# A change to a kernel

A Trainium2 kernel in raw Bass. Each change is traced through the code before it is run; then its result is given, and at the end why.

## The inputs

From the reference program:

~~~python
D_MODEL = 2048
BATCH = 1
SEQ = 256
DEPTH = 2
DEC_BATCH = 8
DEC_SEQ = 8
PAST_LEN = 2048
PAGE_SIZE = 128
N_META = 16
EPS = 1e-6
MLSTM_HEADS = 4
MLSTM_DV = D_MODEL // MLSTM_HEADS
MLSTM_DK = MLSTM_DV // 2
MLSTM_CHUNK = 64
QK_WIDTH = MLSTM_HEADS * MLSTM_DK
V_WIDTH = MLSTM_HEADS * MLSTM_DV
MLSTM_IN_WIDTH = 2 * QK_WIDTH + 2 * V_WIDTH + 2 * MLSTM_HEADS
POOL_WINDOWS = (2, 4, 8, 16)
POOL_GROUPS = len(POOL_WINDOWS)
POOL_GROUP_DIM = D_MODEL // POOL_GROUPS
POOL_PAD = max(POOL_WINDOWS) - 1
D_FF = (8 * D_MODEL // 3 + 127) // 128 * 128
CONV_WIDTH = 3
CONV_PAD = CONV_WIDTH - 1
N_MLSTM_LAYERS = (DEPTH + 1) // 2
N_POOL_LAYERS = DEPTH // 2
kernel_name = 'mlstm_pool_hybrid_decode_step'
~~~

The reference program's inputs, by name, type and shape:

~~~text
x_prompt: float32 [1, 256, 2048]
x_sample: float32 [8, 8, 2048]
state_mlstm_C: float32 [1, 8, 4, 256, 512]
state_mlstm_n: float32 [1, 8, 4, 256]
state_mlstm_m: float32 [1, 8, 4]
state_pool: float32 [1, 8, 15, 2048]
state_ffn_conv: float32 [2, 8, 2, 5504]
meta_tokens: float32 [16, 2048]
norm_mix: float32 [2, 2048]
norm_ffn: float32 [2, 2048]
norm_final: float32 [2048]
w_mlstm_in: float32 [1, 2048, 6152]
b_mlstm_gate: float32 [1, 8]
g_mlstm_out: float32 [1, 2048]
w_mlstm_out: float32 [1, 2048, 2048]
w_pool: float32 [1, 4, 512, 512]
pool_scale: float32 [1, 2048]
w_up: float32 [2, 2048, 11008]
conv_w: float32 [2, 3, 5504]
conv_b: float32 [2, 5504]
w_down: float32 [2, 5504, 2048]
~~~

## The kernel

This version passes the check below. Parts that the changes do not touch are left out, as marked.

~~~python
from contextlib import ExitStack
import concourse.bass as bass
from concourse import mybir
F32 = mybir.dt.float32
F32R = mybir.dt.float32r
ALU = mybir.AluOpType
ACT = mybir.ActivationFunctionType
P = 128
D = 2048
KT = D // P
META, SEQ = 16, 256
NP = META + SEQ
NB, NS = 8, 8
T = NP + NB * NS
H, DK, DV = 4, 256, 512
QK_W = H * DK
V_W = H * DV
EPS = 1e-6
F = 5504
FT = F // P
TOK = [(0, 128), (128, 128), (256, T - 256)]
TL = TOK[2][1]
PADW = 15
CW = 512
SLOTS = 4
X0, X1, X2, XW = 0, NP, NP + NP - 128, NP + NP - 128 + TL
SEQW = PADW + NS
UW = PADW + NP + NB * SEQW
GW = 2 + NP + NB * (2 + NS)
BIG = -1.0e38
C_HEAD = 3 * (KT // 2) + 4 * 2
C_FFN0 = H * C_HEAD
PASS_T = 8
N_PASS = FT // PASS_T
C_PASS = 4 * (KT // 2) + 4 * (PASS_T // 2)
TAIL_T = FT - N_PASS * PASS_T
C_TAIL = 2 * (KT // 2) + 4 * 2
C_POOL = C_FFN0 + N_PASS * C_PASS + C_TAIL
C_FFN1 = C_POOL + 4 * 2
HB = 2 * N_PASS + 1
C_END = C_FFN1 + N_PASS * C_PASS + C_TAIL
E_HEAD = 12 + 16
E_FFN0 = H * E_HEAD
E_PASS = 16 + 16
E_TAIL = 2 * TAIL_T + 16
E_POOL = E_FFN0 + N_PASS * E_PASS + E_TAIL
E_FFN1 = E_POOL + 16
E_END = E_FFN1 + N_PASS * E_PASS + E_TAIL
G0 = [0, META - 2]
A0 = [0, META]
class Chain:
    def __init__(self, eng, sem):
        self.eng, self.sem, self.base, self.n = eng, sem, 0, 0
    def __call__(self, ins):
        ins.then_inc(self.sem, 1)
        self.n += 1
        self.eng.wait_ge(self.sem, self.base + self.n)
    def mark(self, ins):
        ins.then_inc(self.sem, 1)
        self.n += 1
    def sync(self):
        self.eng.wait_ge(self.sem, self.base + self.n)
def wait_apart(eng, passed, semaphore, value):
    eng.wait_ge(semaphore, value)
    eng.sem_inc(passed, 1)
def program(nc, I, O):
    with ExitStack() as ctx:
        def sb(name, shape, dt=F32):
            return ctx.enter_context(nc.sbuf_tensor(name, shape, dt))
        def sem(name):
            return ctx.enter_context(nc.semaphore(name))
        bank = [ctx.enter_context(nc.psum_tensor(f"bank{i}", [P, 512], F32)) for i in range(8)]
        SA, SB = bank[0:4], bank[4:8]
        YB = [SA[2], SA[3], SA[0], SA[1]] + SB
        x = sb("x", [P, KT, T])
        xh = sb("xh", [P, KT, T], F32R)
        xl = sb("xl", [P, KT, T], F32R)
# ... lines 78 to 109 left out
        AREA = 15700
        area = sb("area", [P, AREA])
        def view(at, n, parts=P):
            assert at + n <= AREA
            return area[0:parts, at:at + n]
# ... lines 115 to 121 left out
        X = view(6528, XW)
# ... lines 123 to 127 left out
        WI = view(9216, NB * NS)
# ... lines 129 to 145 left out
        E = view(0, 4 * GW).rearrange("p (f t) -> p f t", t=GW)
# ... lines 147 to 155 left out
        U = view(7668, KT * UW).rearrange("p (f t) -> p f t", t=UW)
        Wa, Wb = (view(at, 2 * UW).rearrange("p (f t) -> p f t", t=UW) for at in (1920, 6644))
        PD = view(4224, 4 * T).rearrange("p (f t) -> p f t", t=T)
# ... lines 159 to 163 left out
        def seqs(ap, pad=0):
            return ap.rearrange("p (b s) -> p b s", s=NS + pad)[:, :, pad:]
# ... lines 166 to 174 left out
        st_sq, st_squ = sem("square_ready"), sem("square_used")
        xh_done, xl_done = sem("xh_done"), sem("xl_done")
        ssq_ready, rms_mm, rt_ready, r_ready = sem("ssq_ready"), sem("rms_mm"), sem("rt_ready"), sem("r_ready")
        wgg_ready, gates_mm = sem("wgg_ready"), sem("gates_mm")
# ... lines 179 to 190 left out
        cp_ready, cst_ready, cst_stored = sem("cp_ready"), sem("cst_ready"), sem("cst_stored")
        n_ready, n_read, nst_step = sem("n_ready"), sem("n_read"), sem("n_new")
        ss_done, z_ready, z_sqrt, hn_ready = sem("ss_done"), sem("z_ready"), sem("z_sqrt"), sem("hn_ready")
        ht_ready, hf_ready, hh_ready, hl_ready = sem("ht_ready"), sem("hf_ready"), sem("hh_ready"), sem("hl_ready")
        hb_landed = [sem(f"hb_landed{s}") for s in range(2)]
        hist_mm, hist_read, tail_mm, tail_read = sem("hist_mm"), sem("hist_read"), sem("tail_mm"), sem("tail_read")
        tail_stored = [sem(f"tail_stored{s}") for s in range(2)]
        tap0_ready, taps_ready, silu_ready = sem("tap0_ready"), sem("taps_ready"), sem("silu_ready")
        gx_ready, u_pads, u_ready = sem("gx_ready"), sem("u_pads"), sem("u_ready")
        in_pool, ph_mm, ph_read, pd_ready = sem("in_pool"), sem("ph_mm"), sem("ph_read"), sem("pd_ready")
        last_ready, hrow_ready = sem("last_ready"), sem("hrow_ready")
        pt_mm, pt_read = sem("pt_mm"), sem("pt_read")
        y_ready, y_mm, no_mm, no_read = sem("y_ready"), sem("y_mm"), sem("no_mm"), sem("no_read")
        y_read = [sem("y_read_scalar"), sem("y_read_vector")]
        stored, pool_stored = sem("stored"), sem("pool_stored")
        block = ctx.enter_context(nc.Block())
        w_in = I["w_mlstm_in"][0].rearrange("(k p) n -> p k n", p=P)
        w_out = I["w_mlstm_out"][0].rearrange("(k p) n -> p k n", p=P)
        w_pool = [I["w_pool"][0, g].rearrange("(k p) n -> p k n", p=P) for g in range(4)]
# ... lines 210 to 212 left out
        def _(sp):
            def chunk(c, k, parts):
                s = k % SLOTS
                if not (isinstance(c, int) and c + k < SLOTS):
                    sp.wait_ge(lo_done, c + (k - SLOTS + 1))
                for to, src in parts:
                    sp.dma_start(to(w_raw[:, s]), src).then_inc(raw_landed[s], 16)
            def by_row(w, k0, c0, n=CW):
                return [(lambda r, j=j: r[:, j, 0:n], w[:, bass.ds(k0 + j, 1), bass.ds(c0, n)].rearrange("p a n -> p (a n)"))
                        for j in range(2)]
            def one_row(w, k0, c0):
                return [(lambda r, j=j: r[:, 0, j * 256:j * 256 + 256],
                         w[:, bass.ds(k0, 1), bass.ds(c0 + j * 256, 256)].rearrange("p a n -> p (a n)"))
                        for j in range(2)]
# ... lines 227 to 250 left out
            def c_load(h, b):
                if not (isinstance(h, int) and h == 0 and b < 4):
                    sp.wait_ge(c_stored[b % 4], 32 * h + 16 * (b // 4))
                src = I["state_mlstm_C"][0, b].rearrange("h (k p) v -> p (h k) v", p=P)
                sp.dma_start(Cr[:, b % 4], src[:, bass.ds(2 * h, 2), :]).then_inc(c_landed[b % 4], 16)
            def head(h, c):
                for k in range(KT // 2):
                    chunk(c, k, [(lambda r, j=j: r[:, :, j * DK:(j + 1) * DK],
                                  w_in[:, 2 * k:2 * k + 2, bass.ds(j * QK_W + h * DK, DK)]) for j in range(2)])
                for blk in range(2):
                    if blk == 1:
                        if isinstance(h, int) and h == 0:
                            sp.wait_ge(gcol_mm, 1)
                        for b in range(4):
                            c_load(h, b)
                    for k in range(KT // 2):
                        chunk(c, 8 + 8 * blk + k, by_row(w_in, 2 * k, 2 * QK_W + blk * V_W + h * DV))
                for n in range(4):
                    for k in range(2):
                        chunk(c, 24 + 2 * n + k, by_row(w_out, h * 4 + 2 * k, n * CW))
                dst = O["C_sample"][0]
                for b in range(NB):
                    sp.wait_ge(c_updated, NB * h + b + 1)
                    sp.dma_start(dst[b].rearrange("h (k p) v -> p (h k) v", p=P)[:, bass.ds(2 * h, 2), :],
                                 Cr[:, b % 4]).then_inc(c_stored[b % 4], 16)
                    if 1 <= b <= 4:
                        c_load(h, b - 1 + 4)
            def ffn(i, c, j, nq, nt):
                def histories():
                    for q in range(nq):
                        if not isinstance(j, int) or j:
                            sp.wait_ge(hist_mm, i * HB + 2 * j + q - 1)
                        elif i == 0:
                            sp.wait_ge(hl_ready, 4 * H)
                        else:
                            sp.wait_ge(hist_mm, HB)
                        sp.dma_start(hb[:, q, 0:nt * P],
                                     I["state_ffn_conv"][i].rearrange("b r f -> (b r) f")[:, bass.ds((j * 8 + 4 * q) * P, nt * P)]
                                     ).then_inc(hb_landed[q], 16)
                k0 = 0
                for q in range(nq):
                    for a in range(2):
                        for k in range(KT // 2):
                            if (q, a, k) == (0, 0, SLOTS):
                                histories()
                            chunk(c, k0 + k, by_row(w_up[i], 2 * k, a * F + (j * 8 + 4 * q) * P, nt * P))
                        k0 += KT // 2
                kd = nq * nt
                for n in range(4):
                    if n == 2 and i == 0 and nt < 4:
                        sp.wait_ge(hl_ready, 4 * H + FT)
                        sp.dma_start(pbuf, I["state_pool"][0].rearrange("b r d -> (b r) d")).then_inc(in_pool, 16)
                    for k in range(0, kd, 2):
                        f = by_row if k + 1 < kd else one_row
                        chunk(c, k0, f(w_down[i], j * 8 + k, n * CW))
                        k0 += 1
# ... lines 307 to 339 left out
        def _(pe):
            def split_products(out, kt, s, j, m, xhk, xlk, first, last):
                wh, wl = w_hi[:, s, j, m:m + P], w_lo[:, s, j, m:m + P]
                pe.matmul(out, wh, xhk, start=first, stop=False)
                pe.matmul(out, wh, xlk, start=False, stop=False)
                return pe.matmul(out, wl, xhk, start=False, stop=last)
            def gemm(banks, c, k0, nkt, nt, xhi, xlo, c0, free=None, guard=None, fresh=None, amid=None):
                for i in range((nkt + 1) // 2):
                    if amid and i in amid:
                        amid[i]()
                    s = (k0 + i) % SLOTS
                    pe.wait_ge(lo_done, c + (k0 + i + 1))
                    if fresh:
                        fresh(2 * i)
                    for t in range(nt):
                        if i == 0 and free:
                            free(t)
                        if i == 0 and guard and t in guard:
                            pe.wait_ge(*guard[t])
                        for j in range(min(2, nkt - 2 * i)):
                            kt = 2 * i + j
                            mm_ = split_products(banks[t][:, c0:T], kt, s, j, t * P, xhi[:, kt, c0:T], xlo[:, kt, c0:T],
                                                 kt == 0, kt == nkt - 1)
                    mm_.then_inc(chunk_used, 1)
            def after(e):
                return lambda t: pe.wait_ge(evac, e + (t + 1))
            pe.wait_ge(consts, 1)
            for s, (t0, n) in enumerate(TOK):
# ... lines 368 to 396 left out
            def sum_squares(out, k):
                pe.wait_ge(ssq_ready, k)
                pe.matmul(out, ones[:, :], acc[:, :], start=True, stop=True).then_inc(rms_mm, 1)
            def head(h, c, e):
                first = isinstance(h, int)
                pe.wait_ge(xl_done, KT)
                def stabilisers():
                    if first:
                        pe.wait_ge(rows_ready, 1)
                        for s, (t0, n) in enumerate(TOK):
                            pe.transpose(SB[2][0:n, s * 8:s * 8 + 4], row[8][0:H, t0:t0 + n], ident[0:H, 0:H])
                            m_ = pe.transpose(SB[2][0:n, s * 8 + 4:s * 8 + 8], mtrow[:, t0:t0 + n], ident[0:H, 0:H])
                        m_.then_inc(gcol_mm, 1)
                    else:
                        pe.wait_ge(evac, e)
                    pe.wait_ge(mrow_ready, h + 1)
                    pe.matmul(SB[3][:, 0:T], ones[0:H, :], mm[:, :], start=True, stop=True).then_inc(mb_ready, 1)
# ... lines 414 to 419 left out
                def scores():
                    pe.wait_ge(evac, e + 4)
                    for s, (x0, t0, t1, n) in enumerate(((X0, 0, NP, P), (X1, P, NP, P), (X2, 2 * P, T, TL))):
                        for k in range(2):
                            m_ = pe.matmul(SA[0][0:n, x0:x0 + t1 - t0], qk[:, 2 + k, s * P:s * P + n], qk[:, k, t0:t1],
                                           start=(k == 0), stop=(k == 1))
                    m_.then_inc(s_ready, 1)
                    for k in range(2):
                        for s, (t0, n) in enumerate(TOK):
                            m_ = pe.transpose(SA[1 + k][0:n, s * P:(s + 1) * P], qk[:, 2 + k, t0:t0 + n], ident[:, :])
                    m_.then_inc(kt_ready, 1)
                def values():
                    pe.wait_ge(evac, e + 8)
                    pe.wait_ge(ps_ready, h + 1)
                    pe.wait_ge(ktok_ready, h + 1)
                    for f in range(4):
                        for s, (t0, n) in enumerate(TOK):
                            m_ = pe.transpose(SA[f][0:n, s * P:(s + 1) * P], v[:, f, t0:t0 + n], ident[:, :])
                        m_.then_inc(vt_ready, 1)
                gemm(SB, c, 8, KT, 4, xh, xl, 0, free=None if first else after(e - 4), guard=guard, amid={2: scores})
                gemm(SB, c, 16, KT, 4, xh, xl, 0, free=after(e + 4), amid={3: values})
                pe.wait_ge(vtok_v, h + 1)
                pe.wait_ge(vtok_a, h + 1)
# ... lines 443 to 479 left out
                def prompt_state(k):
                    pe.wait_ge(wkp_ready, h + 1)
                    pe.wait_ge(ss_done, 3 * h + 3)
                    pe.wait_ge(hn_ready, 3 * h + k + 1)
                    for s, (t0, n) in enumerate(TOK):
                        m_ = pe.matmul(SA[k][:, :], wkp[0:n, s, k * P:(k + 1) * P], vtok[0:n, s, :],
                                       start=(s == 0), stop=(s == 2))
                    m_.then_inc(cp_ready, 1)
# ... lines 488 to 500 left out
                    m_ = pe.matmul(out[:, 0:1], ktok[:, 1, k * P:(k + 1) * P], X[:, X2 - 1:X2], start=False, stop=True)
                m_.then_inc(n_ready, 1)
                guard = {0: (cst_ready, 2 * h + 1), 1: (cst_ready, 2 * h + 2), 3: (n_read, h + 1)}
                for n in range(4):
                    gemm((SA, SB)[n % 2], c, 24 + 2 * n, 4, 4, hh, hl, 0,
                         free=after(e + 4 + 4 * n) if n >= 2 else None, guard=guard if n == 0 else None,
                         fresh=(lambda kt: pe.wait_ge(hl_ready, 4 * h + (kt + 2))) if n == 0 else None)
            def ffn(i, c, e, j, nq, nt, amid_last=None):
                first = isinstance(j, int) and j == 0
                fresh = (lambda kt: pe.wait_ge(xl_done, (1 + 2 * i) * KT + kt + 2)) if first else None
                n_q = nq * nt
                eb = 0
                k0 = 0
                for q in range(nq):
                    hj = i * HB + 2 * j + q
                    def history():
                        pe.wait_ge(evac, e + eb)
                        if first and q == 0 and i == 1:
                            pe.wait_ge(pt_read, 8)
                        wait_apart(pe, pe_passed, hb_landed[q], 16 * (j + 1 + (i * (N_PASS + 1 - q))))
                        for t in range(nt):
                            m_ = pe.transpose(SB[2][:, t * 2 * NB:(t + 1) * 2 * NB], hb[:, q, t * P:(t + 1) * P],
                                              ident[0:2 * NB, 0:2 * NB])
                        m_.then_inc(hist_mm, 1)
                    amid = {4: history}
                    if first and q == 0 and i == 1:
                        amid = {1: lambda: pool_tails(0), 4: lambda: pool_tails(1), 6: history}
                    gemm(SA, c, k0, KT, nt, xh, xl, G0[i], free=after(e + (eb - 8)), fresh=fresh if q == 0 else None,
                         guard={2: (tail_read, hj)} if q == 1 else None, amid=amid)
                    k0 += KT // 2
                    if first and q == 0:
                        pe.wait_ge(evac, e)
                        sum_squares(SB[3][:, 0:T], (1, 3)[i])
                    guard = {2: (hist_read, hj + 1)}
                    if first and q == 0:
                        guard[3] = (rt_ready, (2, 4)[i])
                    gemm(SB, c, k0, KT, nt, xh, xl, A0[i], free=after(e + (eb - 4)), guard=guard,
                         amid={4: lambda: tails(q, nt, hj + 1)})
                    k0 += KT // 2
                    eb += 2 * nt
                hj = i * HB + 2 * j + nq
                for n in range(4):
                    if n == 0:
                        free = lambda t: pe.wait_ge(evac, e + (eb - nt))
                    elif n == 1:
                        free = lambda t: pe.wait_ge(evac, e + eb)
                    else:
                        free = after(e + (eb + 4 * n - 8))
                    gemm((SA, SB)[n % 2], c, k0, n_q, 4, hh, hl, A0[i], free=free, guard={2: (tail_read, hj)} if n == 0 else None,
                         fresh=(lambda kt: pe.wait_ge(hl_ready, 4 * H + i * FT + 8 * j + min(kt + 2, n_q))) if n == 0 else None,
                         amid={1: amid_last} if n == 3 and amid_last else None)
                    k0 += (n_q + 1) // 2
            def tails(q, nt, n):
                pe.wait_ge(last_ready, n)
                for t in range(nt):
                    m_ = pe.transpose(SA[2][0:2 * NB + 2, t * P:(t + 1) * P], last[:, q, t], ident[:, :])
                m_.then_inc(tail_mm, 1)
            def pool_history():
                pe.wait_ge(evac, E_POOL - 4)
                pe.wait_ge(in_pool, 16)
                for kt in range(KT):
                    m_ = pe.transpose(SA[kt // 4][:, (kt % 4) * 120:(kt % 4) * 120 + 120], pbuf[:, kt * P:(kt + 1) * P],
                                      ident[0:120, 0:120])
                m_.then_inc(ph_mm, 1)
            def pooling():
                pe.wait_ge(evac, E_POOL)
                sum_squares(SB[3][:, 0:T], 2)
                for g in range(4):
                    guard = [{t: (ph_read, 4) for t in range(4)}, {3: (rt_ready, 3)}, None, None][g]
                    gemm((SA, SB)[g % 2], C_POOL, 2 * g, 4, 4, xh[:, 4 * g:4 * g + 4], xl[:, 4 * g:4 * g + 4], 0,
                         free=after(E_POOL + 4 * g - 8) if g >= 2 else None, guard=guard,
                         fresh=lambda kt: pe.wait_ge(xl_done, 2 * KT + 4 * g + kt + 2))
            def pool_tails(samples):
                if samples:
                    pe.wait_ge(pt_read, 4)
                    pe.wait_ge(hrow_ready, KT)
                else:
                    pe.wait_ge(evac, E_POOL + 16)
                for kt in range(KT):
                    n, rows = (NB * PADW, hrow[:, kt]) if samples else (PADW, U[:, kt, NP:NP + PADW])
                    m_ = pe.transpose(SB[kt // 4][0:n, (kt % 4) * P:(kt % 4 + 1) * P], rows, ident[:, :])
                m_.then_inc(pt_mm, 1)
            def normalisers():
                pe.wait_ge(evac, E_END - 4)
                for k in range(2):
                    m_ = pe.transpose(SA[0][0:NB * H, k * P:(k + 1) * P], nT[:, k].rearrange("p b h -> p (b h)"), ident[:, :])
                m_.then_inc(no_mm, 1)
                for k in range(2):
                    m_ = pe.transpose(SA[1][0:H, k * P:(k + 1) * P], nP[:, k], ident[:, :])
                m_.then_inc(no_mm, 1)
# ... lines 591 to 627 left out
        def _(act):
            def hi(c, k):
                s = k % SLOTS
                if isinstance(c, int) and c + k >= C_END:
                    return
                act.wait_ge(raw_landed[s], c * 8 + 32 * (k // SLOTS + 1))
                if not (isinstance(c, int) and c + k < SLOTS):
                    act.wait_ge(chunk_used, c + (k - SLOTS + 1))
                nc.scalar.activation(w_hi[:, s], w_raw[:, s], ACT.Copy).then_inc(hi_done, 1)
            def his(c, k0, k1):
                for k in range(k0, k1):
                    hi(c, k)
            def hand_over(stage, n, chunks=None, root=None):
                e = (0, E_FFN0, E_POOL, E_FFN1, E_END)[stage] - 16
                gain = (0, 2, 1, 3, 4)[stage] * KT
# ... lines 643 to 663 left out
            def rms(ps, k):
                act.wait_ge(rms_mm, k)
                nc.scalar.activation(rt[:, :], ps[:, 0:T], ACT.Sqrt, bias=eps[:, :], scale=1.0 / D).then_inc(rt_ready, 1)
            def sqrt_table():
                nc.scalar.activation(warm[:, :], eps[:, :], ACT.Sqrt).then_inc(warmed, 1)
            his(0, 0, SLOTS)
            act.wait_ge(st_ev, 13)
            for kt in range(KT):
                nc.scalar.activation(xh[:, kt], x[:, kt], ACT.Copy, scale=par[:, kt:kt + 1]).then_inc(xh_done, 1)
                if kt >= 4:
                    act.wait_ge(st_squ, kt - 3)
# ... lines 675 to 681 left out
            def head(h, c, e):
                first = isinstance(h, int) and h == 0
                his(c, 4, 9)
                if first:
                    act.wait_ge(gcol_a, 1)
                    nc.scalar.activation(gcol[:, :, 1], gcol[:, :, 1], ACT.Exp, scale=-1.0).then_inc(gcol_em, 1)
                act.wait_ge(mb_read, h + 1)
                nc.scalar.activation(X, X, ACT.Exp)
                nc.scalar.activation(WI, WI, ACT.Exp).then_inc(x_exp, 1)
                his(c, 9, 14)
                act.wait_ge(kt_ready, h + 1)
                for k in range(2):
# ... lines 694 to 696 left out
                m_.then_inc(ktok_ready, 1)
                his(c, 14, 22)
                for f in range(2):
                    act.wait_ge(vt_ready, 4 * h + f + 1)
# ... lines 701 to 703 left out
                m_.then_inc(vtok_a, 1)
                his(c, 22, 23)
                act.wait_ge(vtok_a, h + 1)
                act.wait_ge(vtok_v, h + 1)
                nc.scalar.activation(vh[0:TL, :], vtok[0:TL, 2, :], ACT.Copy).then_inc(vh_ready, 1)
                def keys_high(b0, b1):
                    for b in range(b0, b1):
                        act.wait_ge(wkb_ready, NB * h + b + 1)
                        nc.scalar.activation(wkbh[0:TL, b % 2], wkb[0:TL, b % 2], ACT.Copy).then_inc(wkbh_ready, 1)
                keys_high(0, 2)
                his(c, 23, 28)
                act.wait_ge(evac, e + 12)
                nc.scalar.activation(o, o, ACT.Sigmoid).then_inc(sig_done, 1)
# ... lines 717 to 726 left out
                for k in range(2):
                    act.wait_ge(cp_ready, 2 * h + k + 1)
                    if not first:
                        act.wait_ge(cst_stored, 16 * h)
                    nc.scalar.activation(Cst[:, k], SA[k][:, :], ACT.Copy).then_inc(cst_ready, 1)
# ... lines 732 to 738 left out
                for n in range(4):
                    his(c, 28 + 2 * n, 30 + 2 * n)
                    if isinstance(h, int) and h == H - 1:
                        hand_over(1, n)
            def ffn(i, c, e, j, nq, nt):
                first = isinstance(j, int) and j == 0
                a0 = A0[i]
                eb = k0 = 0
                for q in range(nq):
                    hj = i * HB + 2 * j + q
                    pooled = i == 1 and first and q == 0
                    if pooled:
                        his(c, 4, 5)
                        act.wait_ge(pt_mm, 1)
                        act.wait_ge(hrow_ready, KT)
                        for n in range(4):
                            nc.scalar.activation(pstp[:, n * 512:(n + 1) * 512], SB[n][0:PADW, :], ACT.Copy).then_inc(pt_read, 1)
                        his(c, 5, 8)
                        act.wait_ge(pt_mm, 2)
                        for n in range(4):
                            nc.scalar.activation(psto[:, n * 512:(n + 1) * 512], SB[n][0:NB * PADW, :],
                                                 ACT.Copy).then_inc(pt_read, 1)
                        act.wait_ge(pt_read, 8)
                        act.dma_start(O["pool_prompt"][0, 0], pstp).then_inc(pool_stored, 16)
                        act.dma_start(O["pool_sample"][0].rearrange("b r d -> (b r) d"), psto).then_inc(pool_stored, 16)
                        his(c, 8, 10)
                    else:
                        his(c, k0 + 4, k0 + 8)
                    act.wait_ge(hist_mm, hj + 1)
                    if not (i == 0 and first and q == 0):
                        act.wait_ge(last_ready, hj)
                        act.wait_ge(taps_ready, i * FT + 8 * j + 4 * q)
                    else:
                        act.wait_ge(e_zero, 1)
                    nc.scalar.activation(E[:, 0:nt, 2 + NP:].rearrange("p f (b s) -> p f b s", s=NS + 2)[:, :, :, 0:2],
                                         SB[2][:, 0:nt * 2 * NB].rearrange("p (f b s) -> p f b s", b=NB, s=2),
                                         ACT.Copy).then_inc(hist_read, 1)
                    his(c, k0 + (10 if pooled else 8), k0 + 12)
                    if first and q == 0:
                        rms(SB[3], (1, 3)[i])
                    for t in range(nt):
                        act.wait_ge(evac, e + (eb + t + 1))
                        nc.scalar.activation(Tt[:, t, a0:GW - 2], E[:, t, a0 + 2:GW], ACT.Identity,
                                             bias=cp[:, 3, 4 * q + t:4 * q + t + 1],
                                             scale=cp[:, 2, 4 * q + t:4 * q + t + 1]).then_inc(tap0_ready, 1)
                    for t in range(nt):
                        act.wait_ge(taps_ready, i * FT + 8 * j + (4 * q + t + 1))
                        nc.scalar.activation(Tt[:, t, a0:GW - 2], Tt[:, t, a0:GW - 2], ACT.Silu).then_inc(silu_ready, 1)
                    his(c, k0 + 12, k0 + 16)
                    tails(i, j, q, nt, hj + 1)
                    his(c, k0 + 16, k0 + 19)
                    for t in range(nt):
                        act.wait_ge(evac, e + (eb + nt + t + 1))
# ... lines 792 to 796 left out
                if nt < 4:
                    if i == 0:
                        act.wait_ge(u_pads, 1)
                    for n in range(4):
                        if i == 0 and n == 3:
                            def root():
                                sqrt_table()
                                rms(SB[3], 2)
                            hand_over(2, n, lambda: his(c, k0 + 4 + n * nd, k0 + 4 + (n + 1) * nd), root)
                            continue
                        his(c, k0 + 4 + n * nd, k0 + 4 + (n + 1) * nd)
                        hand_over((2, 4)[i], n)
                        if i == 1 and n == 2:
# ... lines 810 to 812 left out
                else:
                    his(c, k0 + 4, k0 + 4 + 4 * nd)
            def tails(i, j, q, nt, n):
                act.wait_ge(tail_mm, n)
                if not (i == 0 and isinstance(j, int) and j == 0):
                    act.wait_ge(tail_stored[q], 32 * (j + i * (N_PASS + 1 - q)))
                nc.scalar.activation(tst[:, q, 0:nt * P], SA[2][0:2 * NB + 2, 0:nt * P], ACT.Copy).then_inc(tail_read, 1)
                act.wait_ge(tail_read, n)
                cols = bass.ds((j * 8 + 4 * q) * P, nt * P)
                act.dma_start(O["conv_prompt"][i, 0][:, cols], tst[0:2, q, 0:nt * P]).then_inc(tail_stored[q], 16)
                act.dma_start(O["conv_sample"][i].rearrange("b r f -> (b r) f")[:, cols],
                              tst[2:2 * NB + 2, q, 0:nt * P]).then_inc(tail_stored[q], 16)
            def pooling():
# ... lines 826 to 830 left out
                for g in range(4):
                    for t in range(4):
                        act.wait_ge(pd_ready, 2 * g + t // 2 + 1)
                        nc.scalar.activation(xh[:, 4 * g + t], PD[:, t], ACT.Copy).then_inc(xh_done, 1)
                    if g:
                        his(C_POOL, 2 + 2 * g, 4 + 2 * g)
                for n in range(4):
                    if n == 2:
                        his(C_POOL, 10, 12)
                    hand_over(3, n)
            head(0, 0, 0)
# ... lines 842 to 864 left out
        def _(dve):
            step = Chain(dve, dve_step)
            V = nc.vector
            def lo(c, k):
                s = k % SLOTS
                if isinstance(c, int) and c + k >= C_END:
                    return
                dve.wait_ge(hi_done, c + (k + 1))
                V.tensor_tensor(w_lo[:, s], w_raw[:, s], w_hi[:, s].bitcast(F32), ALU.subtract).then_inc(lo_done, 1)
            def los(c, k0, k1):
                for k in range(k0, k1):
                    lo(c, k)
            def x_low(stage, gain, c0, k0, k1):
                for kt in range(k0, k1):
                    dve.wait_ge(xh_done, stage * KT + kt + 1)
                    V.scalar_tensor_tensor(xl[:, kt, c0:], x[:, kt, c0:], par[:, gain * KT + kt:gain * KT + kt + 1],
                                           xh[:, kt, c0:].bitcast(F32), ALU.mult, ALU.subtract).then_inc(xl_done, 1)
            def inv_rms(k):
                dve.wait_ge(rt_ready, k)
                V.reciprocal(rbc[:, :], rt[:, :]).then_inc(r_ready, 1)
                dve.wait_ge(r_ready, k)
            def add_to_x(banks, n, c0):
                for t in range(4):
                    V.tensor_tensor(x[:, 4 * n + t, c0:], banks[t][:, c0:T], x[:, 4 * n + t, c0:], ALU.add).then_inc(evac, 1)
# ... lines 889 to 924 left out
            def head(h, c, e):
                first = isinstance(h, int) and h == 0
                if not first:
                    dve.wait_ge(mb_ready, h)
                V.tensor_scalar(mm[:, :], mrow[:, :], negeye[:, bass.ds(h, 1)], None, ALU.mult).then_inc(mrow_ready, 1)
                los(c, 4, 9)
                if first:
# ... lines 932 to 980 left out
                dve.wait_ge(vh_ready, h + 1)
                V.tensor_tensor(vl[0:TL, :], vtok[0:TL, 2, :], vh[0:TL, :].bitcast(F32), ALU.subtract).then_inc(vl_ready, 1)
                los(c, 24, 27)
                dve.wait_ge(chunk_used, c + 24)
# ... lines 985 to 995 left out
                def new_states(b0, b1):
                    for b in range(b0, b1):
                        dve.wait_ge(cnew_ready, NB * h + b + 1)
                        for k in range(2):
                            m_ = V.scalar_tensor_tensor(Cr[:, b % 4, k], Cr[:, b % 4, k], WI[:, NS * b + NS - 1:NS * b + NS],
                                                        SB[2 * (b % 2) + k][:, :], ALU.mult, ALU.add)
                        m_.then_inc(c_updated, 1)
# ... lines 1003 to 1008 left out
                for s, (t0, n) in enumerate(TOK):
                    V.tensor_scalar(hn[0:n, s], SA[s][0:n, :], stat[0:n, 7, s:s + 1], None, ALU.mult).then_inc(hn_ready, 1)
                new_states(NB - 1, NB)
                dve.wait_ge(ht_ready, h + 1)
# ... lines 1013 to 1015 left out
                for f in range(4):
                    dve.wait_ge(hh_ready, 4 * h + f + 1)
                    V.tensor_tensor(hl[:, f], hf[:, f], hh[:, f].bitcast(F32), ALU.subtract).then_inc(hl_ready, 1)
                dve.wait_ge(n_ready, h + 1)
                for k in range(2):
# ... lines 1021 to 1033 left out
            def qmb(k):
                return qm[:, k].rearrange("p (b s) -> p b s", s=TL + NS)[:, :, META:META + NS]
            def ffn(i, c, e, j, nq, nt):
                first = isinstance(j, int) and j == 0
                a0, g0 = A0[i], G0[i]
                eb = k0 = 0
                V.tensor_copy(cp[:, :, 0:nq * nt], cpar[:, i, :, bass.ds(8 * j, nq * nt)])
                for q in range(nq):
                    los(c, k0 + 4, k0 + 11)
                    if first and q == 0:
                        inv_rms((2, 4)[i])
                    dve.wait_ge(chunk_used, c + (k0 + 8))
                    if not (i == 0 and first and q == 0):
                        dve.wait_ge(last_ready, i * HB + 2 * j + q)
                    if i == 1 and first and q == 0:
                        dve.wait_ge(pt_mm, 2)
                    for t in range(nt):
                        V.tensor_tensor(E[:, t, 2 + g0:2 + NP], SA[t][:, g0:NP], rbc[:, g0:NP], ALU.mult)
                        V.tensor_tensor(seqs(E[:, t, 2 + NP:], 2), seqs(SA[t][:, NP:T]), seqs(rbc[:, NP:T]), ALU.mult).then_inc(evac, 1)
                    lo(c, k0 + 11)
                    dve.wait_ge(hist_read, i * HB + 2 * j + q + 1)
                    for t in range(nt):
                        f = 4 * q + t
                        dve.wait_ge(tap0_ready, i * FT + 8 * j + (f + 1))
                        step(V.scalar_tensor_tensor(Tt[:, t, a0:GW - 2], E[:, t, a0 + 1:GW - 1], cp[:, 1, f:f + 1],
                                                    Tt[:, t, a0:GW - 2], ALU.mult, ALU.add))
                        V.scalar_tensor_tensor(Tt[:, t, a0:GW - 2], E[:, t, a0:GW - 2], cp[:, 0, f:f + 1],
                                               Tt[:, t, a0:GW - 2], ALU.mult, ALU.add).then_inc(taps_ready, 1)
                    for t in range(nt):
                        dve.wait_ge(silu_ready, i * FT + 8 * j + (4 * q + t + 1))
                        V.tensor_tensor(Sp[:, t, a0:NP], Tt[:, t, a0:NP], rbc[:, a0:NP], ALU.mult)
                        m_ = V.tensor_tensor(seqs(Sp[:, t, NP:T]),
                                             Tt[:, t, 2 + NP:].rearrange("p (b s) -> p b s", s=NS + 2)[:, :, 0:NS],
                                             seqs(rbc[:, NP:T]), ALU.mult)
                        step.mark(m_)
                    los(c, k0 + 12, k0 + 19)
                    dve.wait_ge(chunk_used, c + (k0 + 16))
                    step.sync()
                    for t in range(nt):
                        V.tensor_tensor(fh[:, t, a0:], SB[t][:, a0:T], Sp[:, t, a0:], ALU.mult).then_inc(evac, 1)
                    for t in range(nt):
                        dve.wait_ge(hh_ready, 4 * H + i * FT + 8 * j + (4 * q + t + 1))
                        V.tensor_tensor(hl[:, 4 * q + t, a0:], fh[:, t, a0:], hh[:, 4 * q + t, a0:].bitcast(F32),
                                        ALU.subtract).then_inc(hl_ready, 1)
                    lo(c, k0 + 19)
                    k0 += KT
                    eb += 2 * nt
                nd = (nq * nt + 1) // 2
                for n in range(4):
                    early = nd - 1 if nt == 4 else 0
                    los(c, k0 + 4, k0 + 4 + early)
                    dve.wait_ge(chunk_used, c + (k0 + nd))
                    add_to_x((SA, SB)[n % 2], n, a0)
                    los(c, k0 + 4 + early, k0 + 4 + nd)
                    k0 += nd
            def pooling():
                inv_rms(3)
                def out(g):
                    los(C_POOL, 4 + 2 * g, 6 + 2 * g)
                    dve.wait_ge(chunk_used, C_POOL + 2 * g + 2)
                    for t in range(4):
                        f = 4 * g + t
                        V.scalar_tensor_tensor(x[:, f], (SA, SB)[g % 2][t][:, 0:T], par[:, 6 * KT + f:6 * KT + f + 1], x[:, f],
                                               ALU.mult, ALU.add).then_inc(evac, 1)
                def prompt(ap):
                    return ap[:, :, PADW:PADW + NP]
                def samples(ap):
                    return ap[:, :, PADW + NP:].rearrange("p f (b s) -> p f b s", s=SEQW)[:, :, :, PADW:]
                dve.wait_ge(tail_stored[0], 32 * (N_PASS + 1))
                dve.wait_ge(tail_stored[1], 32 * N_PASS)
                for p in range(KT // 2):
                    g = p // 2
                    w = 2 << g
                    u = U[:, 2 * p:2 * p + 2]
                    pd = PD[:, p % 2 * 2:p % 2 * 2 + 2]
                    if p == 0:
                        dve.wait_ge(gx_ready, 2)
# ... lines 1111 to 1115 left out
                        dve.wait_ge(u_ready, p)
                    dve.wait_ge(ph_read, g + 1)
                    src, n, at = u, 1, 0
                    while n < w:
                        at += n
                        to = (Wa, Wb)[n in (2, 8)]
                        step(V.tensor_tensor(to[:, :, at:], src[:, :, at:], src[:, :, at - n:UW - n], ALU.add))
                        src, n = to, 2 * n
                    if p >= 2:
                        dve.wait_ge(xl_done, 2 * KT + 2 * p - 2)
                    step.mark(V.scalar_tensor_tensor(pd[:, :, 0:NP], prompt(src), 1.0 / w, prompt(u), ALU.mult, ALU.subtract))
                    for t in range(2):
                        V.scalar_tensor_tensor(seqs(pd[:, t, NP:]), seqs(src[:, t, PADW + NP:], PADW), 1.0 / w,
                                               seqs(u[:, t, PADW + NP:], PADW), ALU.mult, ALU.subtract)
                    step.sync()
                    few = pd[:, :, 0:w - 1]
                    step(V.tensor_tensor(few, prompt(src)[:, :, 0:w - 1], rc[:, 0:w - 1].unsqueeze(1).to_broadcast([P, 2, w - 1]),
                                         ALU.mult))
                    V.tensor_tensor(few, few, prompt(u)[:, :, 0:w - 1], ALU.subtract).then_inc(pd_ready, 1)
                    if g and p % 2:
                        out(g - 1)
                out(3)
            step.base, step.n, before = 0, step.n, step.n
            head(0, 0, 0)
            per, step.n = step.n - before, before
            with dve.Fori(1, H - 1) as h:
                step.base = h * per
                head(h, h * C_HEAD, h * E_HEAD)
            step.base, step.n = (H - 1) * per, before
            head(H - 1, (H - 1) * C_HEAD, (H - 1) * E_HEAD)
            dve.wait_ge(hl_ready, 4 * H)
            V.memset(E[:, :, 0:2], 0.0).then_inc(e_zero, 1)
            for i, c, e in ((0, C_FFN0, E_FFN0), (1, C_FFN1, E_FFN1)):
                if i == 1:
                    x_low(3, 3, G0[1], 0, KT)
                before, base = step.n, step.base
                ffn(i, c, e, 0, 2, 4)
                per, step.n = step.n - before, before
                with dve.Fori(1, N_PASS) as j:
                    step.base = j * per + base
                    ffn(i, c + j * C_PASS, e + j * E_PASS, j, 2, 4)
                step.base = (N_PASS - 1) * per + base
                ffn(i, c + N_PASS * C_PASS, e + N_PASS * E_PASS, N_PASS, 1, TAIL_T)
                if i == 0:
# ... lines 1160 to 1164 left out
            for i in range(1, 12, 2):
                s, q = i % 3, i // 3
                n = NB * NS if s == 2 else P
                dve.wait_ge(y_mm, i + 1)
                V.tensor_scalar(ytok[0:n, s, q * 512:(q + 1) * 512], YB[i % 8][0:n, :], stat[0:n, 6, s:s + 1], None,
                                ALU.mult).then_inc(y_read[1], 1)
        @block.gpsimd
        def _(pool):
            step = Chain(pool, pool_step)
            G = nc.gpsimd
# ... lines 1175 to 1203 left out
            def sum_of_squares(k):
                pool.wait_ge(rms_mm, k - 1) if k > 1 else None
                for kt in range(KT):
                    pool.wait_ge(st_sq, k * KT + kt + 1)
                    if kt:
                        pool.wait_ge(st_squ, k * KT + kt)
                        m_ = G.tensor_tensor(acc[:, :], acc[:, :], sqf[:, kt % 4], ALU.add)
                    else:
                        m_ = G.tensor_copy(acc[:, :], sqf[:, 0])
                    m_.then_inc(st_squ, 1)
                pool.wait_ge(st_squ, k * KT + KT)
                pool.sem_inc(ssq_ready, 1)
            def head(h):
                first = isinstance(h, int)
                pool.wait_ge(pm_ready, h + 1)
                pool.wait_ge(ktok_ready, h + 1)
                for b in range(NB):
                    if not (first and b < 2):
                        wait_apart(pool, pool_passed, cnew_ready, NB * h + b - 1)
                    col = X2 + META + NS * b + NS - 1
                    G.tensor_scalar(wkb[0:TL, b % 2], ktok[0:TL, 2], X[0:TL, col:col + 1], None, ALU.mult).then_inc(wkb_ready, 1)
                    wait_apart(pool, pool_passed, wkbh_ready, NB * h + b + 1)
                    G.tensor_tensor(wkbl[0:TL, b % 2], wkb[0:TL, b % 2], wkbh[0:TL, b % 2].bitcast(F32),
                                    ALU.subtract).then_inc(wkbl_ready, 1)
                    if b == 1:
                        G.tensor_scalar(wkp[:, 0], ktok[:, 0], X[:, X1 - 1:X1], None, ALU.mult)
                        G.tensor_scalar(wkp[:, 1], ktok[:, 1], X[:, X2 - 1:X2], None, ALU.mult)
                        G.tensor_scalar(wkp[0:TL, 2], ktok[0:TL, 2], X[0:TL, X2 + META - 1:X2 + META], None,
                                        ALU.mult).then_inc(wkp_ready, 1)
            head(0)
            with pool.Fori(1, H) as h:
                head(h)
            def last_rows(i, e, j, nq, nt):
                for q in range(nq):
                    n = i * HB + 2 * j + q
                    if not (isinstance(j, int) and j == 0):
                        pool.wait_ge(tail_mm, n - 1)
                    elif i:
                        pool.wait_ge(tail_mm, HB)
                    for t in range(nt):
                        wait_apart(pool, pool_passed, evac, e + (2 * nt * q + t + 1))
                        m_ = G.tensor_copy(last[:, q, t].rearrange("p (b s) -> p b s", s=2),
                                           E[:, t, NP - NS:].rearrange("p (b s) -> p b s", s=NS + 2)[:, :, NS:])
                    m_.then_inc(last_ready, 1)
# ... lines 1248 to 1252 left out
            for i, e in ((0, E_FFN0), (1, E_FFN1)):
# ... lines 1254 to 1257 left out
                if i == 0:
                    sum_of_squares(2)
                    pool.wait_ge(r_ready, 3)
                    def times_r(p):
                        u = U[:, 2 * p:2 * p + 2]
                        pool.wait_ge(gx_ready, 2 * p + 2)
                        G.tensor_tensor(u[:, :, PADW:PADW + NP], u[:, :, PADW:PADW + NP],
                                        rbc[:, 0:NP].unsqueeze(1).to_broadcast([P, 2, NP]), ALU.mult)
                        own = u[:, :, PADW + NP:].rearrange("p f (b s) -> p f b s", s=SEQW)[:, :, :, PADW:]
                        G.tensor_tensor(own, own, seqs(rbc[:, NP:]).unsqueeze(1).to_broadcast([P, 2, NB, NS]),
                                        ALU.mult).then_inc(u_ready, 1)
                    times_r(1)
                    for p in range(KT // 2):
                        if p + 2 < KT // 2:
                            times_r(p + 2)
                        for kt in range(2 * p, 2 * p + 2):
                            pool.wait_ge(xh_done, 2 * KT + kt + 1)
                            G.tensor_tensor(xl[:, kt], PD[:, kt % 4], xh[:, kt].bitcast(F32), ALU.subtract).then_inc(xl_done, 1)
                        G.tensor_copy(hrow[:, 2 * p:2 * p + 2].rearrange("p f (b s) -> p f b s", s=PADW),
                                      U[:, 2 * p:2 * p + 2, PADW + NP:].rearrange("p f (b s) -> p f b s", s=SEQW)[:, :, :, NS:]
                                      ).then_inc(hrow_ready, 2)
                    sum_of_squares(3)
            sum_of_squares(4)
INPUTS = ["x_prompt", "x_sample", "state_mlstm_C", "state_mlstm_n", "state_mlstm_m", "state_pool", "state_ffn_conv",
          "meta_tokens", "norm_mix", "norm_ffn", "norm_final", "w_mlstm_in", "b_mlstm_gate", "g_mlstm_out",
          "w_mlstm_out", "w_pool", "pool_scale", "w_up", "conv_w", "conv_b", "w_down"]
OUTPUTS = [("y_prompt", (1, SEQ, D)), ("y_sample", (NB, NS, D)), ("C_prompt", (1, 1, H, DK, DV)), ("n_prompt", (1, 1, H, DK)),
# ... lines 1285 to 1287 left out
def kernel(**inputs):
# ... lines 1289 to 1292 left out
    arrays, I, O = {}, {}, {}
    for name in INPUTS:
        a = np.ascontiguousarray(inputs[name])
        arrays[f"in_{name}"] = a
        I[name] = nc.dram_tensor(f"in_{name}", a.shape, mybir.dt.from_np(a.dtype), kind="ExternalInput").ap()
    for name, shape in OUTPUTS:
        O[name] = nc.dram_tensor(f"out_{name}", shape, F32, kind="ExternalOutput").ap()
# ... lines 1300 to 1303 left out
~~~

## The check

Each version is built for the chip and then run in the instruction-level simulator with its race detector on. The run must end, and the outputs must be finite and agree with the reference within bounds. A version can fail by a data race, a semaphore race, a deadlock, NaN or inf, wrong values, a read of memory that it has not written, or a refusal by the build. The simulator fills memory that was never written with NaN and refuses most reads of bytes that still belong to an earlier tile.

## Change 1, to the kernel above

~~~diff
--- before.py
+++ after.py
@@ -197,6 +197,7 @@
         tail_stored = [sem(f"tail_stored{s}") for s in range(2)]
         tap0_ready, taps_ready, silu_ready = sem("tap0_ready"), sem("taps_ready"), sem("silu_ready")
         gx_ready, u_pads, u_ready = sem("gx_ready"), sem("u_pads"), sem("u_ready")
+        pd_low = sem("pd_low")
         in_pool, ph_mm, ph_read, pd_ready = sem("in_pool"), sem("ph_mm"), sem("ph_read"), sem("pd_ready")
         last_ready, hrow_ready = sem("last_ready"), sem("hrow_ready")
         pt_mm, pt_read = sem("pt_mm"), sem("pt_read")
@@ -507,7 +508,7 @@
                          fresh=(lambda kt: pe.wait_ge(hl_ready, 4 * h + (kt + 2))) if n == 0 else None)
             def ffn(i, c, e, j, nq, nt, amid_last=None):
                 first = isinstance(j, int) and j == 0
-                fresh = (lambda kt: pe.wait_ge(xl_done, (1 + 2 * i) * KT + kt + 2)) if first else None
+                fresh = (lambda kt: pe.wait_ge(xl_done, (1 + i) * KT + kt + 2)) if first else None
                 n_q = nq * nt
                 eb = 0
                 k0 = 0
@@ -524,7 +525,7 @@
                         m_.then_inc(hist_mm, 1)
                     amid = {4: history}
                     if first and q == 0 and i == 1:
-                        amid = {1: lambda: pool_tails(0), 4: lambda: pool_tails(1), 6: history}
+                        amid = {2: lambda: pool_tails(0), 5: lambda: pool_tails(1), 7: history}
                     gemm(SA, c, k0, KT, nt, xh, xl, G0[i], free=after(e + (eb - 8)), fresh=fresh if q == 0 else None,
                          guard={2: (tail_read, hj)} if q == 1 else None, amid=amid)
                     k0 += KT // 2
@@ -569,7 +570,7 @@
                     guard = [{t: (ph_read, 4) for t in range(4)}, {3: (rt_ready, 3)}, None, None][g]
                     gemm((SA, SB)[g % 2], C_POOL, 2 * g, 4, 4, xh[:, 4 * g:4 * g + 4], xl[:, 4 * g:4 * g + 4], 0,
                          free=after(E_POOL + 4 * g - 8) if g >= 2 else None, guard=guard,
-                         fresh=lambda kt: pe.wait_ge(xl_done, 2 * KT + 4 * g + kt + 2))
+                         fresh=lambda kt: pe.wait_ge(pd_low, 4 * g + kt + 2))
             def pool_tails(samples):
                 if samples:
                     pe.wait_ge(pt_read, 4)
@@ -748,12 +749,12 @@
                     hj = i * HB + 2 * j + q
                     pooled = i == 1 and first and q == 0
                     if pooled:
-                        his(c, 4, 5)
+                        his(c, 4, 6)
                         act.wait_ge(pt_mm, 1)
                         act.wait_ge(hrow_ready, KT)
                         for n in range(4):
                             nc.scalar.activation(pstp[:, n * 512:(n + 1) * 512], SB[n][0:PADW, :], ACT.Copy).then_inc(pt_read, 1)
-                        his(c, 5, 8)
+                        his(c, 6, 9)
                         act.wait_ge(pt_mm, 2)
                         for n in range(4):
                             nc.scalar.activation(psto[:, n * 512:(n + 1) * 512], SB[n][0:NB * PADW, :],
@@ -761,7 +762,7 @@
                         act.wait_ge(pt_read, 8)
                         act.dma_start(O["pool_prompt"][0, 0], pstp).then_inc(pool_stored, 16)
                         act.dma_start(O["pool_sample"][0].rearrange("b r d -> (b r) d"), psto).then_inc(pool_stored, 16)
-                        his(c, 8, 10)
+                        his(c, 9, 11)
                     else:
                         his(c, k0 + 4, k0 + 8)
                     act.wait_ge(hist_mm, hj + 1)
@@ -773,7 +774,7 @@
                     nc.scalar.activation(E[:, 0:nt, 2 + NP:].rearrange("p f (b s) -> p f b s", s=NS + 2)[:, :, :, 0:2],
                                          SB[2][:, 0:nt * 2 * NB].rearrange("p (f b s) -> p f b s", b=NB, s=2),
                                          ACT.Copy).then_inc(hist_read, 1)
-                    his(c, k0 + (10 if pooled else 8), k0 + 12)
+                    his(c, k0 + (11 if pooled else 8), k0 + 12)
                     if first and q == 0:
                         rms(SB[3], (1, 3)[i])
                     for t in range(nt):
@@ -1122,7 +1123,7 @@
                         step(V.tensor_tensor(to[:, :, at:], src[:, :, at:], src[:, :, at - n:UW - n], ALU.add))
                         src, n = to, 2 * n
                     if p >= 2:
-                        dve.wait_ge(xl_done, 2 * KT + 2 * p - 2)
+                        dve.wait_ge(pd_low, 2 * p - 2)
                     step.mark(V.scalar_tensor_tensor(pd[:, :, 0:NP], prompt(src), 1.0 / w, prompt(u), ALU.mult, ALU.subtract))
                     for t in range(2):
                         V.scalar_tensor_tensor(seqs(pd[:, t, NP:]), seqs(src[:, t, PADW + NP:], PADW), 1.0 / w,
@@ -1134,7 +1135,9 @@
                     V.tensor_tensor(few, few, prompt(u)[:, :, 0:w - 1], ALU.subtract).then_inc(pd_ready, 1)
                     if g and p % 2:
                         out(g - 1)
+                x_low(3, 3, G0[1], 0, KT // 2)
                 out(3)
+                x_low(3, 3, G0[1], KT // 2, KT)
             step.base, step.n, before = 0, step.n, step.n
             head(0, 0, 0)
             per, step.n = step.n - before, before
@@ -1146,8 +1149,6 @@
             dve.wait_ge(hl_ready, 4 * H)
             V.memset(E[:, :, 0:2], 0.0).then_inc(e_zero, 1)
             for i, c, e in ((0, C_FFN0, E_FFN0), (1, C_FFN1, E_FFN1)):
-                if i == 1:
-                    x_low(3, 3, G0[1], 0, KT)
                 before, base = step.n, step.base
                 ffn(i, c, e, 0, 2, 4)
                 per, step.n = step.n - before, before
@@ -1272,7 +1273,7 @@
                             times_r(p + 2)
                         for kt in range(2 * p, 2 * p + 2):
                             pool.wait_ge(xh_done, 2 * KT + kt + 1)
-                            G.tensor_tensor(xl[:, kt], PD[:, kt % 4], xh[:, kt].bitcast(F32), ALU.subtract).then_inc(xl_done, 1)
+                            G.tensor_tensor(xl[:, kt], PD[:, kt % 4], xh[:, kt].bitcast(F32), ALU.subtract).then_inc(pd_low, 1)
                         G.tensor_copy(hrow[:, 2 * p:2 * p + 2].rearrange("p f (b s) -> p f b s", s=PADW),
                                       U[:, 2 * p:2 * p + 2, PADW + NP:].rearrange("p f (b s) -> p f b s", s=SEQW)[:, :, :, NS:]
                                       ).then_inc(hrow_ready, 2)
~~~

### Trace

1. Hunks in order.
 - Adds semaphore `pd_low`.
 - PE `ffn`: the base of `fresh` goes from `(1 + 2 * i) * KT` to `(1 + i) * KT` on `xl_done`.
 - PE amid for the first layer-1 gemm: `pool_tails(0)`, `pool_tails(1)`, `history` move from 1, 4, 6 to 2, 5, 7 (banks SB, `pt_mm`, `hist_mm`).
 - PE `pooling`: `fresh` waits `pd_low >= 4g+kt+2`.
 - ACT `ffn`, pooled path: `his` ranges become 4-6, 6-9, 9-11, 11-12.
 - DVE `pooling`: the PD reuse wait moves to `pd_low >= 2p-2`; `x_low(3, …)` is split around `out(3)` and removed from the layer loop.
 - GpSimd: the pooling xl write increments `pd_low`.

2. Semaphore totals. The printed incrementers of `xl_done` are now only `x_low` on DVE. `head` needs `xl_done >= KT` = 16. Layer 0 needs 16+kt+2, unchanged, so up to 32. Layer 1 needs 32+kt+2, that is 34 to 48, and the third set of 16 comes from `x_low(3, …)`, 8 and then 8. GpSimd gives `pd_low` 1 to 16. The last pooling gemm needs 4*3+2+2 = 16, which is met. Each of the two names has one incrementing engine, so no wait can be met by a foreign increment. Waits on `xl_done` in left-out lines (643-663, 826-830, 1254-1257) cannot be judged.

3. PD reuse. For p=2, `pd[:, :, 0:NP]` rewrites PD slots 0-1, which GpSimd read for kt 0, 1. The wait is `pd_low >= 2`, and that increment follows the read. For p=7 it is 12, covering kt 10, 11, the tiles of p=5. ACT's read of PD precedes `xh_done`, on which GpSimd waits before its subtract. The reuse is covered for both readers.

4. Does the early `x_low` overwrite xl still needed by pooling? It writes kt 0-7 after the p loop. There `out(1)` has passed `chunk_used >= C_POOL+4`, so gemms 0 and 1, the only pooling readers of xl 0-7, are complete. GpSimd's older writes of those tiles precede `pd_low`, which PE awaited. The second half follows `out(3)`, which waits `C_POOL+8`; gemms 2 and 3 are done. WAR and WAW both close through `chunk_used`.

5. Operands of the early half. It reads `xh[:, kt, c0:]` after `xh_done >= 48+kt+1`, and x tiles 0-7 which `out(0)` and `out(1)` wrote on DVE itself. The Trainium skill says a same-engine read after write still needs a semaphore. How `hand_over` waits on `evac` is left out, but the removed call had that same `xh_done` wait in front of the same x reads. The tiles of x that `out(3)` writes, 12-15, are not read in this half. The slice starts at `G0[1]` = 14, as before; PE also reads from 14.

6. Can DVE block ACT by waiting for `xh_done` 56 before `out(3)`? ACT must reach the end of `hand_over(3, 1)`. Before it: xh copies for g=3 need `pd_ready` 8, given at p=7; `his(C_POOL, 8, 10)` needs `chunk_used` C_POOL+5 and +6, gemm 2. Gemm 2 uses chunks 4, 5, whose lows come from `out(0)`; its free is `E_POOL+1..4`, from `out(0)`.
 Could `hand_over(3, 0)` or `(3, 1)` secretly need `out(3)`? In the passing order `out(3)` begins with `los(C_POOL, 10, 12)`, which waits for highs 10 and 11, and ACT issues those only at `n == 2`, after both hand-overs. Such a need would have deadlocked already. The squares consumer, `sum_of_squares(3)`, sits after GpSimd's p loop, whose inputs need no `out(3)`. This cycle does not exist.

7. PE at the start of layer 1. Chunks 0, 1 are C_POOL+8, +9; their lows are in `out(2)`. SA is free at `after(e - 8)` = E_POOL+9..12, also `out(2)`. Fresh values 34 and 36 come from the first half. At i=2, `pool_tails(0)` waits `evac` E_POOL+16. DVE's `out(3)` needs highs 10, 11, which need `chunk_used` C_POOL+7, +8 (gemm 3), queued before layer 1 and waiting only on `pd_low` 16, lows 6, 7 of `out(1)`, and `evac` from `out(1)`. Thus it finishes independently, and chunks 2, 3 get their lows there.

8. ACT against the new amid places. `his(c, 4, 6)`: highs 4, 5 need c+1 and c+2; PE finishes chunks 0, 1 before its stop at i=2. Then `pt_mm` 1 arrives and ACT copies to `pt_read` 4. `his(c, 6, 9)`: highs 6, 7, 8 need c+3, c+4, c+5; chunks 2, 3, 4 precede the stop at i=5. Chunk 4 needs low 4, available from high 4. `pool_tails(1)` needs `pt_read` 4, present, and gives `pt_mm` 2. `his(c, 9, 11)`: needs c+6, c+7; chunks 5, 6 precede the stop at i=7. Then `history` gives `hist_mm`. High 11 needs c+8, the gemm's end. The ranges are contiguous and no high is skipped or repeated.

9. DVE alongside. After `out(3)`, the second `x_low` half needs `xh_done` 57-64 from `hand_over(3, 2)` and `(3, 3)`, both ahead of ACT's layer-1 work. Then `los(4..10)` takes highs up to 10, all issued before ACT waits on `hist_mm`. Chunk 7 on PE needs low 7 and `xl_done` 48: both are present. SP's chunk 10 needs low 6; `histories()` at chunk 4 needs `hist_mm` HB from layer 0. These feed without a loop.

10. PSUM. `pool_tails(0)` writes SB only after `evac` E_POOL+16, when DVE has finished reading `out(3)`. The second set waits `pt_read` 4, `history` waits `pt_read` 8 before SB[2], and `sum_squares` into SB[3] follows it on PE. Meanwhile gemm writes SA, which `out(2)` has emptied; DVE's `x_low` touches no PSUM. No bank has two engines in it at once.

11. The removed early lines carried only waits on `xh_done`, kept inside `x_low`. The later alias guard `dve.wait_ge(pt_mm, 2)` before E is written still stands. One more semaphore against the 256 on the core, of which some are reserved, is small.

12. Weighing. The riskiest access is the first-half write of xl[0..7] before `out(3)`; `dve.wait_ge(chunk_used, C_POOL + 2 * g + 2)` for g=1 closes it. The riskiest wait, on `xh_done` 56, is closed by the position of `his(C_POOL, 10, 12)`. No printed line yields a fault, and the remaining risk is a left-out wait with the old `xl_done` count. A pass is forecast.

Verdict before the run: it passes the check (chance of passing: 88 in 100).

### Result

The version passed the check.

## Why change 1 passed

A near version failed with a semaphore race:

~~~text
SemaphoreRace: DVE (I-15936) increments semaphore 125:xl_done from 48 to 49 and is not ordered after PE (I-8231)'s wait for it >= 46, which can be met by Pool (I-17146) (incremented it to 45), Pool (I-17148) (incremented it to 46) and also by Pool (I-17146) (incremented it to 45) and this update: on hardware the wait may pass after either.
~~~

From that version to this one (the hunks that bear on the fault; 4 others are left out):

~~~diff
--- before.py
+++ after.py
@@ -198,4 +198,5 @@
         tap0_ready, taps_ready, silu_ready = sem("tap0_ready"), sem("taps_ready"), sem("silu_ready")
         gx_ready, u_pads, u_ready = sem("gx_ready"), sem("u_pads"), sem("u_ready")
+        pd_low = sem("pd_low")
         in_pool, ph_mm, ph_read, pd_ready = sem("in_pool"), sem("ph_mm"), sem("ph_read"), sem("pd_ready")
         last_ready, hrow_ready = sem("last_ready"), sem("hrow_ready")
@@ -508,5 +509,5 @@
             def ffn(i, c, e, j, nq, nt, amid_last=None):
                 first = isinstance(j, int) and j == 0
-                fresh = (lambda kt: pe.wait_ge(xl_done, (1 + 2 * i) * KT + kt + 2)) if first else None
+                fresh = (lambda kt: pe.wait_ge(xl_done, (1 + i) * KT + kt + 2)) if first else None
                 n_q = nq * nt
                 eb = 0
@@ -570,5 +571,5 @@
                     gemm((SA, SB)[g % 2], C_POOL, 2 * g, 4, 4, xh[:, 4 * g:4 * g + 4], xl[:, 4 * g:4 * g + 4], 0,
                          free=after(E_POOL + 4 * g - 8) if g >= 2 else None, guard=guard,
-                         fresh=lambda kt: pe.wait_ge(xl_done, 2 * KT + 4 * g + kt + 2))
+                         fresh=lambda kt: pe.wait_ge(pd_low, 4 * g + kt + 2))
             def pool_tails(samples):
                 if samples:
@@ -1123,5 +1124,5 @@
                         src, n = to, 2 * n
                     if p >= 2:
-                        dve.wait_ge(xl_done, 2 * KT + 2 * p - 2)
+                        dve.wait_ge(pd_low, 2 * p - 2)
                     step.mark(V.scalar_tensor_tensor(pd[:, :, 0:NP], prompt(src), 1.0 / w, prompt(u), ALU.mult, ALU.subtract))
                     for t in range(2):
@@ -1273,5 +1274,5 @@
                         for kt in range(2 * p, 2 * p + 2):
                             pool.wait_ge(xh_done, 2 * KT + kt + 1)
-                            G.tensor_tensor(xl[:, kt], PD[:, kt % 4], xh[:, kt].bitcast(F32), ALU.subtract).then_inc(xl_done, 1)
+                            G.tensor_tensor(xl[:, kt], PD[:, kt % 4], xh[:, kt].bitcast(F32), ALU.subtract).then_inc(pd_low, 1)
                         G.tensor_copy(hrow[:, 2 * p:2 * p + 2].rearrange("p f (b s) -> p f b s", s=PADW),
                                       U[:, 2 * p:2 * p + 2, PADW + NP:].rearrange("p f (b s) -> p f b s", s=SEQW)[:, :, :, NS:]
~~~

The change runs `x_low(3, 3, G0[1], 0, KT // 2)` before `out(3)`, so DVE refills xl while the last pooling gemm may not yet have started.

In the near version GpSimd's pooling subtract and `x_low` both incremented `xl_done`. PE's pooling `fresh` waited `2 * KT + 4 * g + kt + 2`, which for g=3, kt=0 is 32 + 12 + 2 = 46. The message names that wait and DVE's step from 48 to 49. DVE reaches this step without waiting for gemm 3 or for GpSimd's 46th increment, so its increment could stand in for GpSimd's 46th, and PE would read xl[13] before it is written.

Here `.then_inc(pd_low, 1)` gives GpSimd its own count. The readers are `pd_low >= 4 * g + kt + 2` on PE and `pd_low >= 2 * p - 2` on DVE. `xl_done` then has one printed incrementer, and layer 1 starts at `(1 + i) * KT`, from 34 to 48.

In the original kernel the shared name was safe because `x_low` came after `out(3)`, whose `chunk_used` wait of C_POOL + 8 follows every pooling wait on PE.

The rule comes from the message: an increment that a wait does not count on, but that can meet it, must be ordered after that wait or after the increments that the wait counts. The memory itself is kept by `chunk_used` C_POOL + 4 in `out(1)` for the first half of xl, and by C_POOL + 8 in `out(3)` for the second.

The trace in hindsight. The forecast was right. Step 2 decided it: one incrementing engine per name, with layer-1 waits of 34 to 48 on `xl_done`, whose total is 48, and a total of 16 on `pd_low`, which is the very point on which the near version failed. Step 4 closes the overwriting of xl, and step 6 the possible cycle through `xh_done` 56; both recount correctly, as do the chunk counts in steps 7 to 9.



Steps 2, 5 and 12 left doubts resting on unprinted lines: other waits on `xl_done`, and how `hand_over` orders x. The pass settles that, in the simulator, no such wait caused a fault and no race on x was found. It shows nothing about the chip.

To carry over. When a producer's work is moved ahead of the wait that separated it from another engine's increments of the same semaphore, check whether its increments can meet the older waits; a separate semaphore per engine, with every base recounted, closes this.
